# A change to a kernel

A Trainium2 kernel in raw Bass. Each change is traced through the code before it is run; then its result is given, and at the end why.

## The inputs

From the reference program:

~~~python
D_MODEL = 1024
BATCH = 1
SEQ = 128
DEPTH = 2
DEC_BATCH = 1
DEC_SEQ = 256
PAST_LEN = 128
GRID_W = 64
N_MIXERS = 2
N_LAYERS_A = (DEPTH + 1) // 2
N_LAYERS_B = DEPTH // 2
HD_A = 64
H_A = D_MODEL // (2 * HD_A)
H_B = 16
HD_B = D_MODEL // H_B
NA_KH = 8
NA_KW = 16
ROPE_BASE = 10000.0
N_GROUPS = 4
EXP_PER_GROUP = 8
N_EXPERTS = N_GROUPS * EXP_PER_GROUP
TOP_K = 2
D_EXPERT = 512
MOE_BLOCK = 128
Q_BLOCK = 128
LN_EPS = 1e-5
DEEPNORM_ALPHA = (2.0 * DEPTH) ** 0.25
DEEPNORM_BETA = (8.0 * DEPTH) ** -0.25
kernel_name = 'hybrid_diffattn_natten_hmoe_prefix_step'
_drawn_inputs = setup_inputs
def setup_inputs(seed: int = 0) -> dict:
    key = jax.random.key(seed)
    ks = jax.random.split(key, 26)
    f32 = jnp.float32
    D = D_MODEL
    def nrm(k, shape, scale):
        return jax.random.normal(k, shape, f32) * scale
    return {
        'x_prompt': nrm(ks[0], (BATCH, SEQ, D), 1.0),
        'x_sample': nrm(ks[1], (DEC_BATCH, DEC_SEQ, D), 1.0),
        'cache_a_k': nrm(ks[2], (DEC_BATCH, N_LAYERS_A, PAST_LEN, 2 * H_A, HD_A), 1.0),
        'cache_a_v': nrm(ks[3], (DEC_BATCH, N_LAYERS_A, PAST_LEN, H_A, 2 * HD_A), 1.0),
        'cache_b_k': nrm(ks[4], (DEC_BATCH, N_LAYERS_B, PAST_LEN, H_B, HD_B), 1.0),
        'cache_b_v': nrm(ks[5], (DEC_BATCH, N_LAYERS_B, PAST_LEN, H_B, HD_B), 1.0),
        'c': nrm(ks[6], (DEC_BATCH, D), 1.0),
        'c_ctx': nrm(ks[7], (D,), 1.0),
        'w_ada': nrm(ks[8], (DEPTH, D, 6 * D), 0.5 * D ** -0.5),
        'b_ada': nrm(ks[9], (DEPTH, 6 * D), 0.02),
        'ln_g': 1.0 + nrm(ks[10], (DEPTH, 2, D), 0.02),
        'ln_b': nrm(ks[11], (DEPTH, 2, D), 0.02),
        'w_qkv_a': nrm(ks[12], (N_LAYERS_A, D, 3 * D), D ** -0.5),
        'lam_a': nrm(ks[13], (N_LAYERS_A, 4, HD_A), 0.1),
        'subln_a': 1.0 + nrm(ks[14], (N_LAYERS_A, 2 * HD_A), 0.02),
        'w_o_a': nrm(ks[15], (N_LAYERS_A, D, D), DEEPNORM_BETA * D ** -0.5),
        'w_qkv_b': nrm(ks[16], (N_LAYERS_B, D, 3 * D), D ** -0.5),
        'rpb_b': nrm(ks[17], (N_LAYERS_B, H_B, 2 * NA_KH - 1, 2 * NA_KW - 1), 0.02),
        'w_o_b': nrm(ks[18], (N_LAYERS_B, D, D), DEEPNORM_BETA * D ** -0.5),
        'w_rg': nrm(ks[19], (DEPTH, D, N_GROUPS), D ** -0.5),
        'b_rg': nrm(ks[20], (DEPTH, N_GROUPS), 0.01),
        'w_re': nrm(ks[21], (DEPTH, D, N_EXPERTS), D ** -0.5),
        'b_re': nrm(ks[22], (DEPTH, N_EXPERTS), 0.01),
        'w_gate': nrm(ks[23], (DEPTH, N_EXPERTS, D, D_EXPERT), D ** -0.5),
        'w_up': nrm(ks[24], (DEPTH, N_EXPERTS, D, D_EXPERT), D ** -0.5),
        'w_down': nrm(ks[25], (DEPTH, N_EXPERTS, D_EXPERT, D), DEEPNORM_BETA * D_EXPERT ** -0.5),
    }
def setup_inputs(seed=0):
    import zlib
    import numpy as np
    out = dict(_drawn_inputs(seed))
    spreads = {}
    factors = {'cache_b_k': 6.238,
     'cache_b_v': 5.197,
     'lam_a': 8.0,
     'subln_a': 31.501,
     'rpb_b': 200.0,
     'b_rg': 54.463,
     'b_re': 64.0}
    for name, (base, spread) in spreads.items():
        noise = np.random.default_rng([zlib.crc32(name.encode()), seed]).standard_normal(out[name].shape)
        drawn = base * np.exp(spread * noise) if base else spread * noise
        out[name] = jnp.asarray(drawn.astype(out[name].dtype))
    for name, factor in factors.items():
        out[name] = (out[name] * factor).astype(out[name].dtype)
    return out
~~~

## The kernel

This version passes the check below. Parts that the changes do not touch are left out, as marked.

~~~python
from contextlib import ExitStack
import math
import numpy as np
import concourse.bass as bass
from concourse import mybir
P = 128
D = 1024
KD = D // P
NT = 3
LAYERS = 2
HEADS = 16
HD = 64
PAIRS = HEADS // 2
NE = 32
# ... lines 15 to 17 left out
TOPK = 2
G = 4
BLK = P // G
FW = DE // G
W = 2 * FW
WD = D // G
NB = (NT * P * TOPK + NE * (BLK - 1)) // BLK
NBX = NB + 2
RING = 6
HALVES = 2
GU, DN = 4, 2
POOL_CHUNKS = (3, 5)
CH = 2048
GRID_W = 64
NA_KH, NA_KW = 8, 16
ROWS = 256 // GRID_W
BM = 6
SCALE = HD ** -0.5
ALPHA = (2.0 * LAYERS) ** 0.25
EPS = 1e-5
# ... lines 38 to 47 left out
C_ID, C_POS, C_FLIP, C_TRI, C_ONE, C_IOTA, C_TOK, C_ROPE, C_WIN, C_THR, C_SPARE, C_PIECE, C_SEL, C_ZERO = np.cumsum(
# ... lines 49 to 52 left out
T_NACT = T_CUM + N_CUM
T_NBLK, T_LAST, T_ODD, T_EVEN, T_N = (T_NACT + i for i in range(1, 6))
# ... lines 55 to 81 left out
def backbone_kernel(nc, x_prompt, x_sample, cache_a_k, cache_a_v, cache_b_k, cache_b_v, c, c_ctx,
# ... lines 83 to 86 left out
    with ctx:
        def sb(name, shape, dt=F32):
            return ctx.enter_context(nc.sbuf_tensor(name, shape, dt))
# ... lines 90 to 92 left out
        def sem(name):
            return ctx.enter_context(nc.semaphore(name))
        def sem2(name):
            return [sem(f"{name}_{l}") for l in range(LAYERS)]
        cst = sb("cst", [P, C_ZERO])
        x = sb("x", [P, NT, D])
        modb = sb("modb", [P, 4, D])
        wr = sb("wr", [P, LAYERS, KD, NG + NE])
        br = sb("br", [P, LAYERS, NG + NE])
# ... lines 102 to 107 stand in the diff
        negm = sb("negm", [P, 2, 2])
        sums = sb("sums", [P, 2, 2])
        rsum = sb("rsum", [P, 2 * HEADS])
        st = sb("st", [P, 2, 6])
        mv = sb("mv", [P, NT, 2])
        var = sb("var", [P, 8])
        newt = sb("newt", [P, 8])
        rstd = sb("rstd", [P, 8])
        gatew = sb("gatew", [P, 2, NT])
        sloti = sb("sloti", [P, 2 * NT], I32)
        rowi = sb("rowi", [P, NBX], I32)
        idy = sb("idy", [P, 1], I32)
# ... lines 120 to 125 left out
        qkv, hT, qT, kT, kctx, vctx, o = overlay([
# ... lines 127 to 129 left out
        rope, t1 = overlay([("rope", [P, 4, 512], F32), ("t1", [P, D], F32)])
        (btab,) = overlay([("btab", [P, HEADS * BM * GRID_W], F32)])
        yo, xs, xg, sg, hp, hm, _, mst, mbias = overlay([
# ... lines 133 to 141 left out
        lnb = kT[:, :, :].rearrange("p k n -> p (k n)").rearrange("p (v d) -> p v d", v=4)
        rt = kT[:, :, :].rearrange("p k n -> p (k n)")
        ypair = qkv[:, :, :].rearrange("p t n -> p (t n)").rearrange("p (s d) -> p s d", d=D)
        hank = o[:, :, :].rearrange("p t n -> p (t n)")
        ps_t = ctx.enter_context(nc.psum_tensor("ps", [P, 8 * 512], F32))
        ps = ps_t[:, :].rearrange("p (b n) -> p b n", b=8)
        def tile_ps(t):
            return ps_t[:, 1024 * t:1024 * (t + 1)]
        ident = cst[:, C_ID:C_ID + P]
        ones = cst[:, C_ONE:C_ONE + P]
        tri = cst[:, C_TRI:C_TRI + P]
        mdram = nc.dram_tensor("mdram", (LAYERS, 2, 6 * D), F32).ap()
        xmod = nc.dram_tensor("xmod", (NT * P, D), F32).ap()
# ... lines 155 to 161 stand in the diff
        mt_ps, mt_rdy, hp_act, hp_dve = sem("mt_ps"), sem("mt_rdy"), sem("hp_act"), sem("hp_dve")
        mbias_ld = sem("mbias_ld")
        mblk_saved = [sem(f"mblk_saved{i}") for i in range(2)]
        mblk_ev = sem("mblk_ev")
        mod_ld, mod_used, lnb_ld = sem("mod_ld"), sem("mod_used"), sem("lnb_ld")
        lam_rdy = sem("lam_rdy")
        pad_zero, pad_done = sem("pad_zero"), sem("pad_done")
        hank_ld, flip_done, flip_used = sem("hank_ld"), sem("flip_done"), sem("flip_used")
        out_done = sem("out_done")
        ctx_ld = sem2("ctx_ld")
        h_rdy, hT_ps, hT_rdy = sem2("h_rdy"), sem2("hT_ps"), sem2("hT_rdy")
        qkv_done, qkv_ev = sem2("qkv_done"), sem2("qkv_ev")
        wo_done = sem2("wo_done")
        roped = sem("roped")
        qk_ps, qT_ev, kT_ev = sem2("qk_ps"), sem2("qT_ev"), sem2("kT_ev")
        sc_done, negm_rdy, exp_done, comb_done = sem2("sc_done"), sem2("negm_rdy"), sem2("exp_done"), sem2("comb_done")
        pT_done, pT_ev, pv_done, o_ev, o_rdy = sem2("pT_done"), sem2("pT_ev"), sem2("pv_done"), sem2("o_ev"), sem2("o_rdy")
        oT_ps, oT_rdy = sem2("oT_ps"), sem2("oT_rdy")
        xm_rdy, xmod_w, xT_ps, xT_rdy = sem2("xm_rdy"), sem2("xmod_w"), sem2("xT_ps"), sem2("xT_rdy")
        rt_pe, rt_dve, rt_act = sem2("rt_pe"), sem2("rt_dve"), sem2("rt_act")
        tab_rdy, tok_rdy = sem2("tab_rdy"), sem2("tok_rdy")
        moe_land = [[sem(f"moe_land{l}_{i}") for i in range(RING)] for l in range(LAYERS)]
        gu_used, dn_used = sem2("gu_used"), sem2("dn_used")
# ... lines 185 to 192 stand in the diff
        QKV_B = ADA1 + 3 * KD
        WO0.append(QKV_B + 12)
        MOE0 = [QKV_B, WO0[1] + WO_N]
# ... lines 196 to 208 left out
        ADA_BANK = (6, 6, 7, 7, 0, 6)
        def wait_chunk(eng, n):
            eng.wait_ge(st_land[n % RING], 16 * (n // RING + 1))
        def table(eng, col, lo, hi):
            return eng.value_load(tabi[0:1, bass.ds(col, 1)] if not isinstance(col, int) else tabi[0:1, col:col + 1],
                                  min_val=lo, max_val=hi)
        def wait_apart(eng, step, s, value):
            eng.wait_ge(s, value)
            eng.sem_inc(step, 1)
# ... lines 218 to 223 left out
        def _(sp):
            def load_ada(i, k):
                n = ada_chunk(i, k)
                lo = (i % 3) * CH
                sp.wait_ge(st_free, n + 1)
# ... lines 229 to 235 left out
            for l in range(LAYERS):
                wq = w_qkv[l].rearrange("a (k p) n -> p (a k) n", k=KD)
                for cidx in range(12):
                    n = qkv_chunk(l, cidx)
                    g, ck = cidx // 4, cidx % 4
                    sp.wait_ge(st_free, n + 1)
                    if l and cidx < RING:
                        sp.wait_ge(*taken(0, n % RING, freed))
                    sp.dma_start(raw[:, n % RING, :].rearrange("p (k n) -> p k n", k=2),
                                 wq[:, 2 * ck:2 * ck + 2, g * D:(g + 1) * D]).then_inc(st_land[n % RING], 16)
# ... lines 246 to 249 left out
                for c in range(WO_N):
                    n = WO0[l] + c
                    sp.wait_ge(st_free, n + 1)
                    sp.dma_start(raw[:, n % RING, :].rearrange("p (k n) -> p k n", k=2),
                                 wo[:, 2 * c:2 * c + 2, :]).then_inc(st_land[n % RING], 16)
                if l == 0:
                    for i in range(3, 6):
                        for k in range(KD):
                            load_ada(i, k)
# ... lines 259 to 264 stand in the diff
                def load(i):
                    at = odd + i
                    e = table(sp, T_LIST + at, 0, NE - 1)
                    base = (at % HALVES) * RING
                    freed = table(sp, T_CUM + 2 - HALVES + at, 0, NB)
                    for s in range(RING):
                        if isinstance(i, int):
                            sp.wait_ge(st_free, MOE0[l] + RING)
                        else:
                            sp.wait_ge(*taken(l, s, freed))
                            sp.wait_ge(moe_land[l][s], i * 16 + 16)
                        dst = ring[:, bass.ds(base + s, 1), :]
                        if s < GU:
                            src = (w_gate, w_up)[s % 2][l, bass.ds(e, 1)]
                            src = src.rearrange("a (p k) n -> p (a k) n", k=KD)[:, 4 * (s // 2):4 * (s // 2) + 4, :]
                            dst = dst.rearrange("p a (k n) -> p (a k) n", k=4)
                        else:
                            src = w_down[l, bass.ds(e, 1)]
                            src = src.rearrange("a (c m p) n -> p (a c) m n", c=2, m=2)[:, s - GU, :, :]
                            dst = dst.rearrange("p a (m n) -> p (a m) n", m=2)
                        sp.dma_start(dst, src).then_inc(moe_land[l][s], 16)
                load(0)
# ... lines 287 to 292 stand in the diff
                pool.dma_start(bpad[hf], consts[0:HEADS * BM, C_ZERO:C_ZERO + P]).then_inc(pad_zero, 16)
            pool.wait_ge(pad_zero, 32)
            for hf in range(2):
                pool.dma_start(bpad[hf].rearrange("(h m) n -> h m n", m=BM)[:, :, 48:48 + 2 * NA_KW - 1],
                               rpb_b[0, :, 5 - hf:5 - hf + BM, :]).then_inc(pad_done, 16)
            def rows(l, cnd, vec):
                return mdram[l, cnd:cnd + 1, vec * D:(vec + 1) * D].to_broadcast([P, D])
            def load_mod(l, stage):
                for cnd in range(2):
                    for i, vec in enumerate((3 * stage + 1, 3 * stage)):
                        pool.dma_start(modb[:, 2 * cnd + i, :], rows(l, cnd, vec)).then_inc(mod_ld, 16)
            def load_ln(l, stage):
                for cnd in range(2):
                    pool.dma_start(lnb[:, cnd, :], rows(l, cnd, 3 * stage + 2)).then_inc(lnb_ld, 16)
                for i, w in enumerate((ln_g, ln_b)):
                    pool.dma_start(lnb[:, 2 + i, :], w[l, stage:stage + 1, :].to_broadcast([P, D])).then_inc(lnb_ld, 16)
            for l in range(LAYERS):
# ... lines 310 to 312 left out
                if l == 1:
                    for r in range(2):
                        if r:
                            pool.wait_ge(flip_done, 6)
                        for hf in range(2):
                            src = bass.AP(tensor=bpad.tensor, offset=(hf * HEADS * BM + r * 8 * BM) * P,
                                          ap=[[1, 64], [P, 8 * BM], [1, GRID_W]])
                            if r == 0 and hf == 0:
                                pool.wait_ge(pad_done, 32)
                                pool.wait_ge(x_rdy[0], NT)
                            pool.dma_start(hank[64 * hf:64 * hf + 64, :].rearrange("p (a n) -> p a n", n=GRID_W),
                                           src).then_inc(hank_ld, 16)
                nk, nv = ((new_a_k, new_a_v), (new_b_k, new_b_v))[l]
                pool.wait_ge(qkv_ev[l], 6)
                pool.dma_start(nk[0, 0].rearrange("t h d -> t (h d)"), qkv[:, 0, D:2 * D]).then_inc(out_done, 16)
                pool.wait_ge(qkv_ev[l], 9)
                pool.dma_start(nv[0, 0].rearrange("t h d -> t (h d)"), qkv[:, 0, 2 * D:3 * D]).then_inc(out_done, 16)
                if l == 0:
# ... lines 331 to 337 stand in the diff
                pool.wait_ge(pv_done[l], UNITS)
                load_ln(l, 0)
                for t in range(NT):
                    pool.wait_ge(xm_rdy[l], t + 1)
                    pool.dma_start(xmod[t * P:(t + 1) * P, :], qkv[:, t, 0:D]).then_inc(xmod_w[l], 16)
                pool.wait_ge(tok_rdy[l], 1)
                pool.wait_ge(tab_rdy[l], 1)
                n_blk = table(pool, T_NBLK, 24, NB)
                pool.wait_ge(xmod_w[l], 16 * NT)
                pool.wait_ge(out_done, 32 * (l + 1))
                def gather(b):
# ... lines 349 to 351 left out
                    wait_apart(pool, pool_steps, idx_rdy[l], b + 1)
# ... lines 353 to 355 left out
                def store(b):
                    wait_apart(pool, pool_steps, yo_rdy[l], b + 2)
                    pool.tensor_copy(idy[:, :], rowi[:, bass.ds(b, 1)] if not isinstance(b, int) else rowi[:, b:b + 1])\
                        .then_inc(idy_rdy[l], 1)
                    wait_apart(pool, pool_steps, idy_rdy[l], b + 1)
                    pool.indirect_dma_start(out=ybuf.rearrange("r (j w) -> (r j) w", j=G),
                                            out_offset=bass.IndirectOffsetOnAxis(ap=idy[:, 0:1], axis=0),
                                            in_=yo[:, :], in_offset=None).then_inc(y_wr[l], 16)
                def next_gather(b):
                    pool.wait_ge(xs_rdy[l], b + 1)
# ... lines 366 to 392 stand in the diff
            def load(dst, src):
                nonlocal small
                act.dma_start(dst, src).then_inc(ld_small, 16)
# ... lines 396 to 399 left out
            act.dma_start(x[:, 0, :], x_prompt[0]).then_inc(ld_x, 16)
            act.dma_start(x[:, 1:3, :], x_sample[0].rearrange("(t p) d -> p t d", p=P)).then_inc(ld_x, 16)
            act.wait_ge(ld_small, small)
            act.wait_ge(cond_zero, 1)
            act.activation(cond[:, :, 0:2].rearrange("p k c -> p c k"), condr[:, :, :], ACT.Silu).then_inc(cond_rdy, 1)
            load(lamb[:, :], lam_a.rearrange("a f d -> a (f d)").to_broadcast([P, 4 * HD]))
# ... lines 406 to 414 stand in the diff
                    act.wait_ge(mblk_ev, i + 1)
                    lo = (i % 3) * CH
# ... lines 417 to 422 stand in the diff
                act.activation(hT[:, k, P:3 * P].rearrange("p (t n) -> p t n", t=2),
                               ps_t[:, 1024:3072].rearrange("p (t k n) -> p k t n", t=2, k=KD)[:, k],
                               ACT.Identity, bias=modT[:, 0, 1, k:k + 1], scale=modT[:, 1, 1, k:k + 1]).then_inc(hp_act, 1)
            def load_wr(dst, src):
                act.dma_start(dst, src).then_inc(ld_wr, 16)
            for l in range(LAYERS):
                for w, lo, hi in ((w_rg, 0, NG), (w_re, NG, NG + NE)):
                    rows = w[l].rearrange("(j r h b) n -> b r j h n", j=G, h=2, b=G)
                    for b in range(G):
                        for j in range(G):
                            load_wr(wr[b * BLK:(b + 1) * BLK, l, 2 * j:2 * j + 2, lo:hi], rows[b, :, j])
# ... lines 434 to 437 left out
            def take_transposed(dst, done, ready, tiles=range(NT)):
                for t in tiles:
                    act.wait_ge(done, t + 1)
                    act.activation(dst[:, :, t * P:(t + 1) * P], tile_ps(t).rearrange("p (k n) -> p k n", k=KD),
# ... lines 442 to 448 stand in the diff
                            act.wait_ge(qkv_done[l], 2 * g + t + 1)
                        else:
                            act.wait_ge(st_free, RING + qkv_chunk(l, 4 * g + 3) + 1)
                        act.activation(qkv[:, t, g * D:(g + 1) * D], tile_ps(t), ACT.Copy).then_inc(qkv_ev[l], 1)
                    if l == 0 and g < 2:
                        take_ada(1 + g)
                for j in range(PAIRS):
                    act.wait_ge(qk_ps[l], 2 * j + 1)
                    act.activation(qT[:, j, :], ps[:, 4 + 2 * (j % 2), 0:NT * P], ACT.Copy, scale=SCALE).then_inc(qT_ev[l], 1)
                def exps(u):
# ... lines 459 to 464 left out
                    for h in range(2):
                        ins = act.activation(e[:, h, 0:n], ps[:, 2 * (u % 2) + h, 0:n], ACT.Exp,
                                             bias=negm[:, u % 2, h:h + 1], accum_out=sums[:, u % 2, h:h + 1])
                    ins.then_inc(exp_done[l], 1)
                def take_pT(u):
# ... lines 470 to 473 left out
                    if l == 0:
                        act.activation(probT[u % 2][:, 0, 0:n], ps[:, 4 + u % 2, 0:n], ACT.Copy).then_inc(pT_ev[l], 1)
                    else:
                        act.activation(probT[u % 2][:, :, 0:n], ps[:, 4:6, 0:n], ACT.Copy).then_inc(pT_ev[l], 1)
# ... lines 478 to 494 left out
                n_blk = table(act, T_NBLK, 24, NB)
                def body(b):
# ... lines 497 to 499 left out
                    act.activation(hm[:, :, :], ps[:, 3, 0:P].rearrange("p (j n) -> p j n", j=G), ACT.Copy)\
                        .then_inc(hm_rdy[l], 1)
                if l == 0:
                    take_ada(5)
# ... lines 504 to 509 stand in the diff
            pe.sem_inc(st_free, RING)
            for l in range(LAYERS):
                pe.sem_inc(gu_used[l], 2)
                pe.sem_inc(dn_used[l], 2)
                for s in range(RING):
                    pe.sem_inc(moe_land[l][s], 16)
            pe.wait_ge(cond_rdy, 1)
            def ada_wave(i, k):
                if k == 0:
                    pe.wait_ge(mbias_ld, 16 * (i + 1))
                    for j in range(G):
                        mm(ps[j * BLK:(j + 1) * BLK, ADA_BANK[i], :], cst[0:G, C_SEL + j * BLK:C_SEL + (j + 1) * BLK],
# ... lines 522 to 524 left out
                for j in range(G):
                    ins = mm(ps[j * BLK:(j + 1) * BLK, ADA_BANK[i], :], cond[:, k, :],
                             raw[:, n % RING, j * 512:(j + 1) * 512], start=False, stop=(k == KD - 1))
                ins.then_inc(st_free, 1)
            def by_stride(a, k):
# ... lines 530 to 538 stand in the diff
            def project(lhs, nk, k0, slot, last, tile_done):
                for kk in range(nk):
                    k = k0 + kk
                    for t in range(NT):
                        for hf in range(2):
                            ins = mm(ps[:, 2 * t + hf, :], lhs[:, k, t * P:(t + 1) * P],
                                     raw[:, slot, kk * D + hf * 512:kk * D + (hf + 1) * 512],
                                     start=(k == 0), stop=(k == KD - 1))
                        if tile_done is not None and last and kk == nk - 1 and t < NT - 1:
                            ins.then_inc(tile_done, 1)
                ins.then_inc(st_free, 1)
            pe.wait_ge(ld_x, 32)
            for t in range(NT):
                for k in range(KD):
# ... lines 553 to 570 stand in the diff
                    for ck in range(4):
                        n = qkv_chunk(l, 4 * g + ck)
                        wait_chunk(pe, n)
                        project(hT, 2, 2 * ck, n % RING, ck == 3, qkv_done[l])
                        if l == 0 and g < 2:
                            for kk in (2 * ck, 2 * ck + 1):
                                ada_wave(1 + g, kk)
# ... lines 578 to 585 left out
                if l == 0:
                    pe.wait_ge(roped, 4)
                    pe.wait_ge(mblk_ev, 3)
# ... lines 589 to 592 left out
                for j in range(PAIRS):
# ... lines 594 to 597 left out
                    for t in range(NT):
                        ins = nc.tensor.transpose(ps[:, bq, t * P:(t + 1) * P], qkv[:, t, j * P:(j + 1) * P], ident)
                    ins.then_inc(qk_ps[l], 1)
                    kin = [qkv[:, 0, D + j * P:D + (j + 1) * P], kctx[:, j * P:(j + 1) * P],
                           qkv[:, 1, D + j * P:D + (j + 1) * P], qkv[:, 2, D + j * P:D + (j + 1) * P]]
                    for i in range(4):
                        ins = nc.tensor.transpose(ps[:, bk, i * P:(i + 1) * P], kin[i], ident)
                    ins.then_inc(qk_ps[l], 1)
# ... lines 606 to 612 left out
                def scores(u):
# ... lines 614 to 617 left out
                    for h in range(2):
                        ins = mm(ps[:, 2 * (u % 2) + h, 0:keys[t]],
                                 qT[HD * h:HD * (h + 1), j, t * P:(t + 1) * P],
                                 kT[HD * h:HD * (h + 1), j, key0[t]:key0[t] + keys[t]], start=True, stop=not biased)
                    if biased:
                        m0 = (2 - 2 * (t - 1)) * GRID_W
                        for h in range(2):
                            at = (2 * j + h) * BM * GRID_W + m0
                            ins = mm(ps[:, 2 * (u % 2) + h, P:keys[t]], ident, btab[:, at:at + ROWS * GRID_W],
                                     start=False, stop=True)
                    ins.then_inc(sc_done[l], 1)
                def transpose_prob(u):
# ... lines 630 to 633 left out
                    for h in range(maps):
                        for i in range(nk):
                            ins = nc.tensor.transpose(ps[:, 4 + (u % 2 if l == 0 else h), i * P:(i + 1) * P],
                                                      prob[u % 2][:, h, i * P:(i + 1) * P], ident)
                    ins.then_inc(pT_done[l], 1)
                def attend(u):
# ... lines 640 to 645 left out
                    for h in range(maps):
                        lo = j * P + h * w
                        for i in range(nk):
                            ins = mm(tile_ps(3)[:, lo:lo + w], probT[u % 2][:, h, i * P:(i + 1) * P], values(t, i, lo, lo + w),
# ... lines 650 to 662 left out
                def wo_tile(t):
                    for c in range(WO_N):
# ... lines 665 to 667 left out
                        for kk in range(2):
                            k = 2 * c + kk
                            for hf in range(2):
                                ins = mm(ps[:, 2 * t + hf, :], oT[:, k, t * P:(t + 1) * P],
# ... lines 672 to 680 left out
                def logits(t):
                    pe.wait_ge(xT_rdy[l], t + 1)
                    for k in range(KD):
                        ins = mm(ps[:, 6, t * w36:(t + 1) * w36], hT[:, k, t * P:(t + 1) * P], wr[:, l, k, :],
# ... lines 685 to 690 left out
                if l == 0:
                    pe.wait_ge(ld_wr, 16 * LAYERS * (2 * G * G + 2))
# ... lines 693 to 709 left out
                for t in range(NT):
                    ins = mm(ps[0:NE, 5, 0:1], a_all[:, t, :], ones[:, 0:1], start=(t == 0), stop=(t == NT - 1))
                ins.then_inc(rt_pe[l], 1)
# ... lines 713 to 720 left out
                mm(ps[0:1, 2, T_NBLK:T_NBLK + 1], rt[0:NE, 600:601], ones[0:NE, 0:1], start=True, stop=True)\
                    .then_inc(rt_pe[l], 1)
                pe.wait_ge(rt_dve[l], 5)
                for i in range(2 * NT):
                    ins = mm(ps[:, 1, 0:NBX], rt[:, 2400 + i * P:2400 + (i + 1) * P],
# ... lines 726 to 731 stand in the diff
                pe.wait_ge(tok_rdy[l], 1)
                n_act = table(pe, T_NACT, 2, NE)
                even = table(pe, T_EVEN, 0, 1)
                def gate_up(b, slot, landed):
                    pe.wait_ge(xs_rdy[l], b + 1)
                    for half in range(2):
# ... lines 738 to 740 left out
                        for kk in range(4):
                            k = 4 * half + kk
                            for j in range(G):
                                at = kk * DE + j * FW
                                ins = mm(ps[j * BLK:(j + 1) * BLK, 1, 0:W].rearrange("p (a n) -> p a n", a=2), xs[:, k, :],
                                         w[:, :, at:at + FW], start=(k == 0), stop=(k == KD - 1))
                        ins.then_inc(gu_used[l], 1)
                def transpose_h(b):
                    pe.wait_ge(hp_rdy[l], b + 1)
                    nc.tensor.transpose(ps[:, 3, 0:P], hp[:, :], ident).then_inc(ht_done[l], 1)
                def down(b, slot, landed):
                    pe.wait_ge(hm_rdy[l], b + 1)
                    pe.wait_ge(yo_rdy[l], b + 1)
                    for c in range(2):
                        pe.wait_ge(moe_land[l][GU + c], landed)
                        for q in range(2):
                            for j in range(G):
                                ins = mm(ps[j * BLK:(j + 1) * BLK, 5, 0:WD], hm[:, 2 * c + q, :],
                                         ring[:, slot + GU + c, q * D + j * WD:q * D + (j + 1) * WD],
                                         start=(c + q == 0), stop=(c + q == 2))
                        ins.then_inc(dn_used[l], 1)
                with pe.Fori(0, n_act // HALVES) as pair:
                    for half in range(HALVES):
                        at = pair * HALVES + half
                        landed = (at + even) * 16 + 16
                        first = table(pe, T_CUM + 1 + at, 0, NB)
                        end = table(pe, T_CUM + 2 + at, 1, NB)
# ... lines 768 to 772 left out
        def _(dve):
            v = nc.vector
            def chain(ins):
                dve.drain()
                return ins
# ... lines 778 to 792 stand in the diff
            v.tensor_reduce(lam[:, 0:2], lv[:, :, 0, :], AX, ALU.add).then_inc(lam_rdy, 1)
            chain(v.tensor_scalar(subg[:, :], subg[:, :], 1.0 - LAM_INIT, None, ALU.mult))
            dve.wait_ge(lam_rdy, 2)
            chain(v.tensor_tensor(lam[:, 0:1], lam[:, 2:3], lam[:, 3:4], ALU.subtract))
# ... lines 797 to 805 left out
            def rsqrt(r, a, tmp):
                guess(r, a)
                for _ in range(3):
# ... lines 809 to 815 stand in the diff
                    chain(v.scalar_tensor_tensor(modb[:, sc, :], modb[:, sc, :], 1.0, lnb[:, 2, :], ALU.add, ALU.mult))
            def layer_norm_rows(l):
                dve.wait_ge(lnb_ld, 64 * (2 * l + 1))
                for t in range(NT):
                    sc = 0 if t == 0 else 2
# ... lines 821 to 824 left out
                    chain(v.tensor_tensor(t1[:, :], tile_ps(t), lnb[:, 0 if t == 0 else 1, :], ALU.mult))
                    chain(v.scalar_tensor_tensor(x[:, t, :], x[:, t, :], ALPHA, t1[:, :], ALU.mult, ALU.add))
                    for i in range(2):
                        v.bn_stats(st[:, i, :], x[:, t, i * 512:(i + 1) * 512])
                    dve.drain()
                    chain(v.bn_aggr(mv[:, t, :], st[:, :, :].rearrange("p a b -> p (a b)")))
                    chain(v.tensor_scalar(var[:, 0:1], mv[:, t, 1:2], EPS, None, ALU.add))
                    rsqrt(rstd[:, 0:1], var[:, 0:1], newt[:, 0:1])
                    chain(v.tensor_scalar(x[:, t, :], x[:, t, :], mv[:, t, 0:1], rstd[:, 0:1], ALU.subtract, ALU.mult))
                    chain(v.tensor_tensor(t1[:, :], x[:, t, :], modb[:, sc, :], ALU.mult))
                    v.tensor_tensor(qkv[:, t, 0:D].rearrange("p (j b r) -> p j r b", j=G, b=KD),
                                    t1[:, :].rearrange("p (j r b) -> p j r b", j=G, b=KD),
                                    modb[:, sc + 1, :].rearrange("p (j r b) -> p j r b", j=G, b=KD),
                                    ALU.add).then_inc(xm_rdy[l], 1)
                    dve.drain()
                    scale_rows(t)
                dve.sem_inc(mod_used, 1)
# ... lines 842 to 870 stand in the diff
                        dve.wait_ge(qkv_ev[l], 3 * (g + 1))
                        for t in range(1, NT):
                            hv = qkv[:, t, g * D:(g + 1) * D].rearrange("p (h a b j) -> p h a b j", a=2, b=2, j=16)\
# ... lines 874 to 887 left out
                            dve.drain()
                else:
                    dve.wait_ge(mblk_saved[0], 64)
                    dve.wait_ge(mblk_saved[1], 96)
# ... lines 892 to 900 left out
                def maxima(u):
                    t, j = u // PAIRS, u % PAIRS
                    n = keys[t]
                    sc = ps[:, 2 * (u % 2):2 * (u % 2) + 2, :]
                    dve.wait_ge(sc_done[l], u + 1)
                    v.tensor_reduce(negm[:, u % 2, :], sc[:, :, 0:n], AX, ALU.max, negate=True).then_inc(negm_rdy[l], 1)
# ... lines 907 to 1056 left out
                dve.drain()
# ... lines 1058 to 1061 left out
                dve.drain()
                dve.sem_inc(rt_dve[l], 1)
# ... lines 1064 to 1066 left out
                v.tensor_scalar(tabi[:, T_LAST:T_ODD], ps[0:1, 2, T_NBLK:T_LAST], odd[0:1], -1.0, ALU.add, ALU.add)
                v.tensor_copy(tabi[:, T_ODD:T_EVEN], odd[0:1])
                chain(v.tensor_scalar(tabi[:, T_EVEN:T_N], odd[0:1], -1.0, 1.0, ALU.mult, ALU.add))
                dve.sem_inc(tab_rdy[l], 1)
# ... lines 1071 to 1075 left out
                chain(v.tensor_tensor(half, half, val, ALU.add))
                chain(v.tensor_scalar(rowi[:, :], half, float(G), cst[:, C_PIECE:C_PIECE + 1], ALU.mult, ALU.add))
                chain(v.tensor_scalar(half, val, float(NT * P), float(NT * P), ALU.is_ge, ALU.mult))
# ... lines 1079 to 1090 stand in the diff
                    later = not isinstance(b, int)
                    dve.wait_ge(gath[l], b * 16 + 16)
                    if not (not later and b == 0):
# ... lines 1094 to 1098 left out
                def take_y(b):
                    dve.wait_ge(dn_used[l], b * 2 + 4)
                    if not (isinstance(b, int) and b == 0):
                        dve.wait_ge(y_wr[l], b * 16)
# ... lines 1103 to 1105 left out
                    take_x(b + 1)
                    take_y(b)
                take_x(0)
# ... lines 1109 to 1122 stand in the diff
_OUTS = [(1, 128, 1024), (1, 256, 1024), (1, 1, 128, 16, 64), (1, 1, 128, 8, 128), (1, 1, 128, 16, 64),
         (1, 1, 128, 16, 64)]
def kernel(**inputs):
# ... lines 1126 to 1143 left out
~~~

## The check

Each version is built for the chip and then run in the instruction-level simulator with its race detector on. The run must end, and the outputs must be finite and agree with the reference within bounds. A version can fail by a data race, a semaphore race, a deadlock, NaN or inf, wrong values, a read of memory that it has not written, or a refusal by the build. The simulator fills memory that was never written with NaN and refuses most reads of bytes that still belong to an earlier tile.

## Change 1, to the kernel above

~~~diff
--- before.py
+++ after.py
@@ -102,6 +102,8 @@
         condr = sb("condr", [P, 2, KD])
         cond = sb("cond", [P, KD, BLK])
         modT = sb("modT", [P, 2, 2, KD])
+        lnc = sb("lnc", [P, 2, KD])
+        nmr = sb("nmr", [P, NT])
         lamb = sb("lamb", [P, 4 * HD])
         lam = sb("lam", [P, 4])
         subg = sb("subg", [P, P])
@@ -155,7 +157,7 @@
         ybuf = nc.dram_tensor("ybuf", (TOPK * NT * P + BLK, D), F32).ap()
         bpad = nc.dram_tensor("bpad", (2, HEADS * BM, P), F32).ap()
         ld_small = sem("ld_small")
-        ld_x, ld_wr, cond_zero = sem("ld_x"), sem("ld_wr"), sem("cond_zero")
+        ld_x, ld_wr, cond_zero, lnc_ld = sem("ld_x"), sem("ld_wr"), sem("cond_zero"), sem("lnc_ld")
         st_land = [sem(f"st_land{i}") for i in range(RING)]
         st_free = sem("st_free")
         cond_rdy = sem("cond_rdy")
@@ -185,8 +187,10 @@
         idx_rdy, idy_rdy, gath = sem2("idx_rdy"), sem2("idy_rdy"), sem2("gath")
         xs_rdy, hp_rdy, ht_done, sg_rdy, hm_rdy = sem2("xs_rdy"), sem2("hp_rdy"), sem2("ht_done"), sem2("sg_rdy"), sem2("hm_rdy")
         yo_rdy, y_wr = sem2("yo_rdy"), sem2("y_wr")
-        pool_steps, pe_steps = sem("pool_steps"), sem("pe_steps")
-        yg_ld, x_rdy = sem2("yg_ld"), sem2("x_rdy")
+        pool_steps, sp_steps = sem("pool_steps"), sem("sp_steps")
+        yg_ld = [[sem(f"yg_ld{l}_{t}") for t in range(NT)] for l in range(LAYERS)]
+        x_rdy, y_half, nmr_rdy, rt_free = sem2("x_rdy"), sem2("y_half"), sem("nmr_rdy"), sem2("rt_free")
+        h_last, y_out = sem("h_last"), sem("y_out")
         QKV_A = KD
         WO0 = [QKV_A + 12 + 2 * KD]
         ADA1 = WO0[0] + WO_N
@@ -259,6 +263,7 @@
                 sp.wait_ge(tab_rdy[l], 1)
                 n_act = table(sp, T_NACT, 2, NE)
                 odd = table(sp, T_ODD, 0, 1)
+                n_blk = table(sp, T_NBLK, 24, NB)
                 if HALVES == 2:
                     sp.wait_ge(xmod_w[l], 16 * NT)
                     sp.wait_ge(out_done, 32 * (l + 1))
@@ -287,6 +292,16 @@
                 with sp.Fori(1, n_act - odd) as i:
                     load(i)
                 freed = table(sp, T_CUM + n_act, 0, NB)
+                wait_apart(sp, sp_steps, y_wr[l], n_blk * 16)
+                for t in range(NT):
+                    sp.dma_start(ypair[:, 2 * t:2 * t + 2, :],
+                                 ybuf[0:2 * NT * P, :].rearrange("(s t p) d -> p t s d", s=TOPK, p=P)[:, t])\
+                        .then_inc(yg_ld[l][t], 16)
+            for t in range(NT):
+                sp.wait_ge(x_rdy[1], t + 1)
+                dst = y_prompt[0] if t == 0 else y_sample[0, (t - 1) * P:t * P, :]
+                sp.dma_start(dst, x[:, t, :]).then_inc(y_out, 16)
+            sp.wait_ge(y_out, 16 * NT)
         @block.gpsimd
         def _(pool):
             for hf in range(2):
@@ -331,7 +346,7 @@
                     pool.wait_ge(mblk_saved[0], 32)
                     pool.wait_ge(mblk_saved[1], 32)
                 else:
-                    pool.wait_ge(mod_used, 2)
+                    pool.wait_ge(mod_used, 1)
                     pool.wait_ge(mblk_saved[0], 64)
                     pool.wait_ge(mblk_saved[1], 96)
                 load_mod(l, 1)
@@ -366,27 +381,18 @@
                     gather(b + 1)
                 gather(0)
                 next_gather(0)
-                if l == 0:
-                    pool.wait_ge(mod_used, 1)
-                    pool.wait_ge(mblk_saved[1], 64)
-                    load_mod(1, 0)
                 next_gather(1)
                 store(0)
                 with pool.Fori(1, n_blk) as b:
                     next_gather(b + 1)
                     store(b)
+                pool.wait_ge(rt_free[l], 1)
+                load_ln(l, 1)
                 wait_apart(pool, pool_steps, gath[l], n_blk * 16 + 32)
                 wait_apart(pool, pool_steps, y_wr[l], n_blk * 16)
-                load_ln(l, 1)
-                pool.dma_start(ypair[:, 0:2 * NT, :], ybuf[0:2 * NT * P, :].rearrange("(s p) d -> p s d", p=P))\
-                    .then_inc(yg_ld[l], 16)
                 if l == 0:
                     pool.wait_ge(x_rdy[0], NT)
-            for t in range(NT):
-                pool.wait_ge(x_rdy[1], t + 1)
-                dst = y_prompt[0] if t == 0 else y_sample[0, (t - 1) * P:t * P, :]
-                pool.dma_start(dst, x[:, t, :]).then_inc(out_done, 16)
-            pool.wait_ge(out_done, 16 * (4 + NT))
+            pool.wait_ge(out_done, 16 * 4)
         @block.scalar
         def _(act):
             small = 0
@@ -406,9 +412,9 @@
             load(subg[:, :], subln_a.to_broadcast([P, P]))
             def take_ada(i):
                 act.wait_ge(st_free, RING + ada_chunk(i, KD - 1) + 1)
-                if i == 2:
-                    act.wait_ge(mt_ps, 1)
-                elif i > 2:
+                if i == 2 or i == 5:
+                    act.wait_ge(mt_ps, 1 + i // 5)
+                if i > 2:
                     act.wait_ge(mblk_saved[i % 2], 32 * ((i - 1) // 2))
                 act.activation(mst[:, i % 2, :], ps[:, ADA_BANK[i], :], ACT.Copy).then_inc(mblk_ev, 1)
                 if i:
@@ -417,6 +423,12 @@
                     for c in range(2):
                         act.dma_start(mdram[i // 3, c, lo:lo + CH].rearrange("(j n) -> j n", j=G), mst[c:P:BLK, i % 2, :])\
                             .then_inc(mblk_saved[i % 2], 16)
+                if i == 3:
+                    for r, w in enumerate((ln_g, ln_b)):
+                        act.dma_start(mst[2 + r:2 * BLK:BLK, 1, :], w[0, 1].rearrange("(j n) -> j n", j=2)).then_inc(lnc_ld, 16)
+            def take_h(t, k):
+                return act.activation(hT[:, k, t * P:(t + 1) * P], tile_ps(t)[:, k * P:(k + 1) * P], ACT.Identity,
+                                      bias=modT[:, 0, min(t, 1), k:k + 1], scale=modT[:, 1, min(t, 1), k:k + 1])
             take_ada(0)
             act.wait_ge(mt_rdy, 1)
             for k in range(KD):
@@ -442,7 +454,10 @@
                                    ACT.Copy).then_inc(ready, 1)
             for l in range(LAYERS):
                 if l:
-                    take_transposed(hT, hT_ps[l], hT_rdy[l])
+                    for t in range(NT):
+                        act.wait_ge(hT_ps[l], t + 1)
+                        for k in range(KD if t < NT - 1 else KD // 2):
+                            take_h(t, k).then_inc(hp_act, 1)
                 for g in range(3):
                     for t in range(NT):
                         if t < NT - 1:
@@ -504,6 +519,14 @@
                 body(0)
                 with act.Fori(1, n_blk) as b:
                     body(b)
+                for t in range(NT):
+                    act.wait_ge(yg_ld[l][t], 16)
+                    act.activation(o[:, t, :], ypair[:, 2 * t, :], ACT.Copy, scale=gatew[:, 0, t:t + 1]).then_inc(y_half[l], 1)
+                if l == 0:
+                    act.wait_ge(nmr_rdy, 1)
+                    for t in range(2):
+                        act.activation(x[:, t, :], x[:, t, :], ACT.Identity, bias=nmr[:, t:t + 1], scale=rstd[:, t:t + 1])\
+                            .then_inc(h_rdy[1], 1)
         @block.tensor
         def _(pe):
             mm = nc.tensor.matmul
@@ -530,9 +553,9 @@
                 return a.rearrange("p (c k) -> p k c", k=KD)[:, k, :]
             def by_run(a, k):
                 return a[:, k * P:(k + 1) * P]
-            def transpose_tiles(src, ready, done, rows=by_stride, tiles=range(NT)):
+            def transpose_tiles(src, ready, done, rows=by_stride, tiles=range(NT), least=NT):
                 for t in tiles:
-                    pe.wait_ge(ready, t + 1)
+                    pe.wait_ge(ready, min(t + 1, least))
                     for k in range(KD):
                         ins = nc.tensor.transpose(tile_ps(t)[:, k * P:(k + 1) * P], rows(src(t), k), ident)
                     ins.then_inc(done, 1)
@@ -553,18 +576,23 @@
                     nc.tensor.transpose(tile_ps(t)[:, k * P:(k + 1) * P], by_run(x[:, t, :], k), ident)
             for k in range(KD):
                 ada_wave(0, k)
+            def turn_mod(i, bank):
+                for kk in range(4):
+                    ins = nc.tensor.transpose(ps[:, bank, kk * P:(kk + 1) * P], mst[:, i, kk * P:(kk + 1) * P], ident)
+                ins.then_inc(mt_ps, 1)
             pe.wait_ge(mblk_ev, 1)
-            for kk in range(4):
-                ins = nc.tensor.transpose(ps[:, 7, kk * P:(kk + 1) * P], mst[:, 0, kk * P:(kk + 1) * P], ident)
-            ins.then_inc(mt_ps, 1)
+            turn_mod(0, 7)
             for l in range(LAYERS):
                 if l == 0:
                     pe.wait_ge(hp_act, KD)
                     pe.wait_ge(hp_dve, KD)
                 else:
                     pe.wait_ge(mblk_ev, 6)
-                    transpose_tiles(lambda t: qkv[:, t, 0:D], h_rdy[l], hT_ps[l], by_run)
-                    pe.wait_ge(hT_rdy[l], NT)
+                    transpose_tiles(lambda t: x[:, t, :], h_rdy[l], hT_ps[l], by_run, range(2))
+                    pe.wait_ge(h_last, 1)
+                    transpose_tiles(lambda t: x[:, t, :], h_rdy[l], hT_ps[l], by_run, (2,), 2)
+                    pe.wait_ge(hp_act, 3 * KD + KD // 2)
+                    pe.wait_ge(hp_dve, KD + KD // 2)
                 for g in range(3):
                     if g:
                         pe.wait_ge(qkv_ev[l], 3 * g)
@@ -726,6 +754,9 @@
                              rt[:, 3200 + i * NBX:3200 + (i + 1) * NBX], start=(i == 0), stop=(i == 2 * NT - 1))
                 ins.then_inc(rt_pe[l], 1)
                 if l == 0:
+                    pe.wait_ge(mblk_ev, 5)
+                    pe.wait_ge(lnc_ld, 32)
+                    turn_mod(1, 0)
                     for k in range(KD):
                         ada_wave(5, k)
                 pe.wait_ge(tab_rdy[l], 1)
@@ -778,15 +809,20 @@
             v.memset(cond[:, :, :], 0.0).then_inc(cond_zero, 1)
             for l in range(LAYERS):
                 dve.sem_inc(yo_rdy[l], 1)
+            def take_mod(bank):
+                mt = ps[:, bank, :].rearrange("p (k v h c) -> p v c h k", k=4, v=2, h=2)
+                v.tensor_copy(modT[:, 0, :, :].rearrange("p c (h k) -> p c h k", h=2), mt[:, 0, 0:2])
+                v.tensor_scalar(modT[:, 1, :, :].rearrange("p c (h k) -> p c h k", h=2), mt[:, 1, 0:2], 1.0, None, ALU.add)
+                dve.drain()
+            def take_h(t, k):
+                c = min(t, 1)
+                v.tensor_scalar(hT[:, k, t * P:(t + 1) * P], tile_ps(t)[:, k * P:(k + 1) * P], modT[:, 1, c, k:k + 1],
+                                modT[:, 0, c, k:k + 1], ALU.mult, ALU.add).then_inc(hp_dve, 1)
             dve.wait_ge(mt_ps, 1)
-            mt = ps[:, 7, :].rearrange("p (k v h c) -> p v c h k", k=4, v=2, h=2)
-            v.tensor_copy(modT[:, 0, :, :].rearrange("p c (h k) -> p c h k", h=2), mt[:, 0, 0:2])
-            v.tensor_scalar(modT[:, 1, :, :].rearrange("p c (h k) -> p c h k", h=2), mt[:, 1, 0:2], 1.0, None, ALU.add)
-            dve.drain()
+            take_mod(7)
             dve.sem_inc(mt_rdy, 1)
             for k in range(KD):
-                v.tensor_scalar(hT[:, k, 0:P], tile_ps(0)[:, k * P:(k + 1) * P], modT[:, 1, 0, k:k + 1],
-                                modT[:, 0, 0, k:k + 1], ALU.mult, ALU.add).then_inc(hp_dve, 1)
+                take_h(0, k)
             dve.wait_ge(ld_small, 16 * (3 + 2))
             lv = lamb[:, :].rearrange("p (a b d) -> p a b d", a=2, b=2)
             chain(v.tensor_tensor(lv[:, :, 0, :], lv[:, :, 0, :], lv[:, :, 1, :], ALU.mult))
@@ -809,7 +845,7 @@
                     newton(r, a, tmp)
             def fold(l, stage):
                 dve.wait_ge(lnb_ld, 64 * (2 * l + stage + 1))
-                dve.wait_ge(mod_ld, 64 * (2 * l + stage + 1))
+                dve.wait_ge(mod_ld, 64 * (l + 1))
                 for sc in (0, 2):
                     chain(v.scalar_tensor_tensor(t1[:, :], modb[:, sc, :], 1.0, lnb[:, 3, :], ALU.add, ALU.mult))
                     v.tensor_tensor(modb[:, sc + 1, :], t1[:, :], modb[:, sc + 1, :], ALU.add)
@@ -842,29 +878,26 @@
             def scale_rows(t):
                 chain(v.tensor_tensor(x[:, t, :], x[:, t, :], lnb[:, 2, :], ALU.mult))
                 chain(v.tensor_tensor(x[:, t, :], x[:, t, :], lnb[:, 3, :], ALU.add))
-            def layer_norm(l, stage, src, ready):
-                dve.wait_ge(lnb_ld, 64 * (2 * l + stage + 1))
-                for t in range(NT):
-                    chain(v.tensor_tensor(t1[:, :], src(t), lnb[:, 0 if t == 0 else 1, :], ALU.mult))
-                    chain(v.scalar_tensor_tensor(x[:, t, :], x[:, t, :], ALPHA, t1[:, :], ALU.mult, ALU.add))
-                    for i in range(2):
-                        v.bn_stats(st[:, i, :], x[:, t, i * 512:(i + 1) * 512])
-                    dve.drain()
-                    chain(v.bn_aggr(mv[:, t, :], st[:, :, :].rearrange("p a b -> p (a b)")))
-                chain(v.tensor_scalar(var[:, 0:NT], mv[:, :, 1], EPS, None, ALU.add))
-                rsqrt(rstd[:, 0:NT], var[:, 0:NT], newt[:, 0:NT])
-                for t in range(NT):
-                    chain(v.tensor_scalar(x[:, t, :], x[:, t, :], mv[:, t, 0:1], rstd[:, t:t + 1], ALU.subtract, ALU.mult))
-                    if ready is not None:
-                        sc = 0 if t == 0 else 2
-                        chain(v.tensor_tensor(qkv[:, t, 0:D], x[:, t, :], modb[:, sc, :], ALU.mult))
-                        v.tensor_tensor(qkv[:, t, 0:D], qkv[:, t, 0:D], modb[:, sc + 1, :], ALU.add).then_inc(ready, 1)
-                if ready is not None:
-                    dve.drain()
-                    dve.sem_inc(mod_used, 1)
-                for t in range(NT):
-                    scale_rows(t)
-                    dve.sem_inc(x_rdy[l], 1)
+            def spread(l, lo, hi):
+                chain(v.tensor_scalar(var[:, lo:hi], mv[:, lo:hi, 1], EPS, None, ALU.add))
+                rsqrt(rstd[:, lo:hi], var[:, lo:hi], newt[:, lo:hi])
+            def take_experts(l, t):
+                dve.wait_ge(y_half[l], t + 1)
+                chain(v.scalar_tensor_tensor(o[:, t, :], ypair[:, 2 * t + 1, :], gatew[:, 1, t:t + 1], o[:, t, :],
+                                             ALU.mult, ALU.add))
+                if t == 0:
+                    dve.wait_ge(lnb_ld, 64 * (2 * l + 2))
+                chain(v.tensor_tensor(t1[:, :], o[:, t, :], lnb[:, 0 if t == 0 else 1, :], ALU.mult))
+                chain(v.scalar_tensor_tensor(x[:, t, :], x[:, t, :], ALPHA, t1[:, :], ALU.mult, ALU.add))
+                for i in range(2):
+                    v.bn_stats(st[:, i, :], x[:, t, i * 512:(i + 1) * 512])
+                dve.drain()
+                chain(v.bn_aggr(mv[:, t, :], st[:, :, :].rearrange("p a b -> p (a b)")))
+            def finish(t):
+                chain(v.scalar_tensor_tensor(t1[:, :], x[:, t, :], mv[:, t, 0:1], lnb[:, 2, :], ALU.subtract, ALU.mult))
+                v.scalar_tensor_tensor(x[:, t, :], t1[:, :], rstd[:, t:t + 1], lnb[:, 3, :], ALU.mult, ALU.add)\
+                    .then_inc(x_rdy[1], 1)
+                dve.drain()
             for l in range(LAYERS):
                 if l == 0:
                     for g in range(2):
@@ -1079,12 +1112,23 @@
                 chain(v.tensor_tensor(val, val, half, ALU.subtract))
                 chain(v.tensor_scalar(val, val, 0.0, float(G), ALU.max, ALU.mult))
                 v.tensor_scalar(toki[:, :], val, cst[:, C_PIECE:C_PIECE + 1], None, ALU.add).then_inc(tok_rdy[l], 1)
+                if l == 0:
+                    dve.wait_ge(mt_ps, 2)
+                    v.tensor_copy(lnc[:, :, :].rearrange("p c (h k) -> p c h k", h=2),
+                                  ps[:, 0, :].rearrange("p (k v h c) -> p v c h k", k=4, v=2, h=2)[:, 0, 2:4])
+                    take_mod(0)
+                    for c in range(2):
+                        tm = newt[:, :]
+                        chain(v.tensor_tensor(tm, modT[:, 1, c, :], lnc[:, 1, :], ALU.mult))
+                        v.tensor_tensor(modT[:, 0, c, :], modT[:, 0, c, :], tm, ALU.add)
+                        chain(v.tensor_tensor(modT[:, 1, c, :], modT[:, 1, c, :], lnc[:, 0, :], ALU.mult))
                 dve.wait_ge(rt_act[l], 1)
                 chain(v.tensor_reduce(col(9, NT), rx[:, :, 0:NG], AX, ALU.add))
                 chain(v.tensor_scalar(col(12, NT), rx[:, :, NG], 1.0, None, ALU.add))
                 chain(v.tensor_tensor(col(9, NT), col(9, NT), col(12, NT), ALU.mult))
                 chain(v.reciprocal(gatew[:, 0, :], col(9, NT)))
                 chain(v.tensor_tensor(gatew[:, 1, :], gatew[:, 0, :], rx[:, :, NG], ALU.mult))
+                dve.sem_inc(rt_free[l], 1)
                 dve.wait_ge(tab_rdy[l], 1)
                 n_blk = table(dve, T_NBLK, 24, NB)
                 def take_x(b):
@@ -1109,14 +1153,28 @@
                 body(0)
                 with dve.Fori(1, n_blk) as b:
                     body(b)
-                if l == 0:
-                    fold(l, 1)
-                dve.wait_ge(yg_ld[l], 16)
-                for t in range(NT):
-                    chain(v.tensor_scalar(o[:, t, :], ypair[:, t, :], gatew[:, 0, t:t + 1], None, ALU.mult))
-                    chain(v.scalar_tensor_tensor(o[:, t, :], ypair[:, NT + t, :], gatew[:, 1, t:t + 1], o[:, t, :],
-                                                 ALU.mult, ALU.add))
-                layer_norm(l, 1, lambda t: o[:, t, :], h_rdy[1] if l == 0 else None)
+                take_experts(l, 0)
+                take_experts(l, 1)
+                spread(l, 0, 2)
+                if l == 0:
+                    v.scalar_tensor_tensor(nmr[:, 0:2], mv[:, 0:2, 0], -1.0, rstd[:, 0:2], ALU.mult, ALU.mult)\
+                        .then_inc(nmr_rdy, 1)
+                    take_experts(l, 2)
+                    spread(l, 2, 3)
+                    v.tensor_scalar(x[:, 2, :], x[:, 2, :], mv[:, 2, 0:1], rstd[:, 2:3], ALU.subtract, ALU.mult)\
+                        .then_inc(h_last, 1)
+                    dve.wait_ge(hT_ps[1], NT)
+                    for k in range(KD // 2, KD):
+                        take_h(2, k)
+                    for t in range(NT):
+                        scale_rows(t)
+                        dve.sem_inc(x_rdy[l], 1)
+                else:
+                    finish(0)
+                    finish(1)
+                    take_experts(l, 2)
+                    spread(l, 2, 3)
+                    finish(2)
 _INS = ['x_prompt', 'x_sample', 'cache_a_k', 'cache_a_v', 'cache_b_k', 'cache_b_v', 'c', 'c_ctx', 'w_ada', 'b_ada',
         'ln_g', 'ln_b', 'w_qkv_a', 'lam_a', 'subln_a', 'w_o_a', 'w_qkv_b', 'rpb_b', 'w_o_b', 'w_rg', 'b_rg', 'w_re',
         'b_re', 'w_gate', 'w_up', 'w_down']
~~~

### Trace

1. The hunks in order.
- New SBUF `lnc` [P,2,8] and `nmr` [P,3]; new semaphores `lnc_ld`, `sp_steps`, per-tile `yg_ld`, `y_half`, `nmr_rdy`, `rt_free`, `h_last`, `y_out`; `pe_steps` goes.
- SP takes over the `ypair` loads (one per tile) and the final stores.
- Pool: `mod_used` wait becomes 1, `load_mod(1, 0)` is removed, `load_ln(l, 1)` moves ahead of two waits, and the last wait is 64.
- ACT: `take_ada` waits change, `lnc` rows are DMAed into `mst`, `take_h` at layer 1, the first half of the expert sum, and normalising x tiles 0 and 1.
- PE: `turn_mod(1, 0)` into bank 0, and layer-1 transposes from x.
- DVE: `take_mod`, `take_h`, folding g and b into `modT`, `rt_free`, and a new tail replacing `layer_norm`.

2. Do the `mst` rows collide? `take_ada(3)` writes `mst[:, 1, :]`, and `act.wait_ge(mblk_ev, i + 1)` (4) precedes its DMAs. The saves read partitions 32j and 32j+1. The new DMAs write 2,34 (ln_g) and 3,35 (ln_b), each two rows of 512. These are disjoint. PE waits `mblk_ev` 5 and `lnc_ld` 32, which is exactly the full count of two DMAs. Slot 1 is next overwritten by `take_ada(5)`, which waits `mt_ps` 2 and `mblk_saved[1]` 64 (i=1 and i=3). For i=2 the wait is `1 + 2 // 5` = 1, as before. For i=4, `mblk_saved[0]` 32 is the i=2 save.

3. Is the layout right? A transpose puts column kk*128 + 32j + c into bank 0, and the view `(k v h c)` splits j into v and h. The ln rows have j=0,1, hence v=0 and c=2,3, matching `[:, 0, 2:4]`. The chunk for i=3 holds layer-1 shift and scale. `modT[0]` becomes shift+(1+s)b and `modT[1]` becomes (1+s)g, which is the affine of the un-scaled normalised row. `take_mod` drains before the fold, and `tm` is drained before use. `newt` has eight columns, equal to KD.

4. Is bank 0 free for `turn_mod(1, 0)`? `ADA_BANK[4]` is 0, and its ACT read is covered by `pe.wait_ge(mblk_ev, 5)`. The eviction of tile 0 of xT is covered by the `xT_rdy` waits in `logits`. The block loop's printed matmuls use banks 1, 3 and 5, and wave 5 uses 6. The DVE read of bank 0 follows `mt_ps` 2. Routing lines between 693 and 720 are partly left out.

5. Can `mt_ps` 2 deadlock? DVE increments `tab_rdy` and `tok_rdy` before waiting. PE needs `mblk_ev` 5 from ACT's fourth and fifth takes, before `take_ada(5)`. That one precedes `body(0)` and itself needs only PE and ACT's own earlier saves. The places of `take_ada(3)` and `take_ada(4)` are left out; nothing printed closes a cycle.

6. Counts after the removals. `load_mod` now runs once per layer, so `mod_ld` reaches 64 then 128, matching `64 * (l + 1)`. `mod_used` gets one increment in layer 0 from `layer_norm_rows`, after modb's last read, so the wait of 1 is reachable and sufficient. `lnb_ld` ends layer l at `64 * (2l + 2)`. `out_done` has two DMAs per layer, 64 in total.

7. Does the earlier `load_ln(l, 1)` overwrite `rt`, which shares kT? `rt_free` is incremented after the drained `gatew[:, 1, :]`, the last printed use of the `rx`/`col` scratch. PE's last printed read of `rt` is the bank-1 matmul, whose result DVE consumes before `tok_rdy`. The mdram rows needed (vector 5) were gated by earlier `mblk_saved` waits.

8. SP order. All expert loads are issued, then `wait_apart(sp, sp_steps, y_wr[l], n_blk * 16)`. Stores run for b=0 to n_blk-1, so that value is the full count. Layer-1 QKV loads come later, which delays them but forms no cycle, because the blocks need only weights already issued. For t=2 the source rows are s*384 + 256 + p and the slots 4 and 5; ACT reads slot 4 and DVE slot 5.

9. What went with the old Pool order? The `ypair` load used to follow `gath[l] >= n_blk * 16 + 32`; SP does not wait for it. The loop's last trip, b=n_blk-1, calls `next_gather(n_blk)`, hence `gather(n_blk + 1)`. DVE's last `take_x(n_blk)` covers only 16*(n_blk+1). So DVE's waits do not cover the last gather into `xg`. The Trainium skill's DMA page says DMAs on one queue are not ordered; whether SP's wait for the later store closes it is not settled here. Does `xg` share bytes with qkv or o? The overlay bases (lines 120 to 141) are left out. `mst` and `ypair` share no proven bytes, and the printed lines do not show an overlap with `o`. The question stays a risk, without a proven address.

10. Tail of layer 0. ACT increments `y_half` 1,2,3 after each `yg_ld` 16. `gatew` reaches ACT through DVE's later increments in the block chain. `spread(l, 0, 2)` drains rstd, then nmr = -mean*rstd with `nmr_rdy`. ACT rewrites x[:,0] and x[:,1] in place while DVE works on x[:,2] and column 2 of mv, var and rstd. These are disjoint.

11. PE takes `h_rdy[1]` 1, then 2, then `h_last` 1 and `min(3, 2)` = 2. `hp_act` totals 8+8+8+4 = 28, equal to `3 * KD + KD // 2`; `hp_dve` is 8+4 = 12. For tile 2, ACT reads k 0 to 3 (bank 4) while DVE reads k 4 to 7 (bank 5). Simultaneous reads of one bank would be a collision on the PSUM page, and the half-split avoids that. `scale_rows` follows `dve.wait_ge(hT_ps[1], NT)`, so PE has finished reading x, and through PE so has ACT's write.

12. Next overwrite of `ypair`: layer-1 qkv evictions wait `qkv_done`, which follows `h_last`, which follows DVE's last slot-5 read. Layer 1 `finish` computes ((x-mean)*g)*rstd+b, draining t1 before tile 2 reuses it. SP stores at `x_rdy[1]` 1,2,3 and waits `y_out` 48.

13. Space and names: 76 bytes per partition are added. `pe_steps` has no printed use. `hT_rdy[1]` is no longer incremented, and no printed line waits on it at layer 1.

14. Counts, layout and order close wherever lines are printed. The riskiest new access is the joint read of tile 2's PSUM, closed by `range(KD if t < NT - 1 else KD // 2)` against `range(KD // 2, KD)`. The remaining doubt is the last gather of step 9, a possible data race only if hidden overlay offsets let `xg` meet `o` or `ypair`. The forecast is a pass.

Verdict before the run: it passes the check (chance of passing: 70 in 100).

### Result

The version passed the check. It also gave the right result on a Trainium2 chip.

## Why change 1 passed

A near version failed with a semaphore race:

~~~text
SemaphoreRace: DVE (I-4933) increments semaphore 134:h_rdy_1 from 2 to 3 and is not ordered after PE (I-2908)'s wait for it >= 1, which can be met by Activation (I-1420) (incremented it to 1) and also by this update: on hardware the wait may pass after either.
~~~

From that version to this one:

~~~diff
--- before.py
+++ after.py
@@ -191,4 +191,5 @@
         yg_ld = [[sem(f"yg_ld{l}_{t}") for t in range(NT)] for l in range(LAYERS)]
         x_rdy, y_half, nmr_rdy, rt_free = sem2("x_rdy"), sem2("y_half"), sem("nmr_rdy"), sem2("rt_free")
+        h_last, y_out = sem("h_last"), sem("y_out")
         QKV_A = KD
         WO0 = [QKV_A + 12 + 2 * KD]
@@ -300,5 +301,6 @@
                 sp.wait_ge(x_rdy[1], t + 1)
                 dst = y_prompt[0] if t == 0 else y_sample[0, (t - 1) * P:t * P, :]
-                sp.dma_start(dst, x[:, t, :]).then_inc(out_done, 16)
+                sp.dma_start(dst, x[:, t, :]).then_inc(y_out, 16)
+            sp.wait_ge(y_out, 16 * NT)
         @block.gpsimd
         def _(pool):
@@ -391,5 +393,5 @@
                 if l == 0:
                     pool.wait_ge(x_rdy[0], NT)
-            pool.wait_ge(out_done, 16 * (4 + NT))
+            pool.wait_ge(out_done, 16 * 4)
         @block.scalar
         def _(act):
@@ -552,7 +554,7 @@
             def by_run(a, k):
                 return a[:, k * P:(k + 1) * P]
-            def transpose_tiles(src, ready, done, rows=by_stride, tiles=range(NT)):
+            def transpose_tiles(src, ready, done, rows=by_stride, tiles=range(NT), least=NT):
                 for t in tiles:
-                    pe.wait_ge(ready, t + 1)
+                    pe.wait_ge(ready, min(t + 1, least))
                     for k in range(KD):
                         ins = nc.tensor.transpose(tile_ps(t)[:, k * P:(k + 1) * P], rows(src(t), k), ident)
@@ -587,5 +589,7 @@
                 else:
                     pe.wait_ge(mblk_ev, 6)
-                    transpose_tiles(lambda t: x[:, t, :], h_rdy[l], hT_ps[l], by_run)
+                    transpose_tiles(lambda t: x[:, t, :], h_rdy[l], hT_ps[l], by_run, range(2))
+                    pe.wait_ge(h_last, 1)
+                    transpose_tiles(lambda t: x[:, t, :], h_rdy[l], hT_ps[l], by_run, (2,), 2)
                     pe.wait_ge(hp_act, 3 * KD + KD // 2)
                     pe.wait_ge(hp_dve, KD + KD // 2)
@@ -1159,5 +1163,5 @@
                     spread(l, 2, 3)
                     v.tensor_scalar(x[:, 2, :], x[:, 2, :], mv[:, 2, 0:1], rstd[:, 2:3], ALU.subtract, ALU.mult)\
-                        .then_inc(h_rdy[1], 1)
+                        .then_inc(h_last, 1)
                     dve.wait_ge(hT_ps[1], NT)
                     for k in range(KD // 2, KD):
~~~

The riskiest place is the hand-over of the normalised x from two engines to the PE. ACT finishes tiles 0 and 1 with `.then_inc(h_rdy[1], 1)`, while DVE finishes tile 2 on its own, with nothing ordering it behind ACT's two increments.

In the near version DVE's tile-2 instruction also incremented `h_rdy[1]`. The message names this: DVE (I-4933) raises `h_rdy_1`, and PE's (I-2908) wait for >= 1 can be met by Activation (I-1420) or by that update. If DVE came first, PE could transpose x tile 0 before ACT had rewritten it. The rule behind the message: a wait must not be reachable through another increment that is ordered neither after the wait nor after the increments that the wait counts.

The passing version gives DVE its own semaphore, `.then_inc(h_last, 1)`. PE runs tiles 0 and 1 on `h_rdy` 1 and 2, where only ACT counts, then `pe.wait_ge(h_last, 1)`. For tile 2, `min(t + 1, least)` with `least` 2 asks `h_rdy` for 2, which ACT alone supplies; without it the wait for 3 would never be met.

The same edit separates `y_out` from `out_done`, so SP's final stores and Pool's count of 64 no longer share a semaphore. The message does not name that pair, and no run shows whether sharing it was a fault.

The trace in hindsight. The forecast was right. Step 11 holds the deciding facts: `h_rdy[1]` 1, 2, then `h_last` 1 and `min(3, 2)` = 2, with `hp_act` 28 and `hp_dve` 12, which recount correctly. It checks the values but never says that ACT is the sole incrementer of `h_rdy[1]`, so the real risk is closed only in part. Step 6 likewise counts `out_done` to 64 without noting the split from `y_out`. Step 14 names the tile-2 PSUM split as riskiest; that access is sound, but the near failure lay in the semaphore.

Steps 4, 5, 7 and 9 rested partly on left-out lines. The result settles step 9's doubt for the simulator's detector, and the chip run gave the right result, though one run does not exclude a rare overlap.

To carry over. When the last item of a counted hand-over moves to a different engine from the earlier ones, check that each wait value can be met by one set of increments only; otherwise order the unordered engine's increment after the increments that the wait counts, or give that engine its own semaphore.
